# A change to a kernel

A Trainium2 kernel in Tile. Each change is traced through the code before it is run; then its result is given, and at the end why.

## The inputs

From the reference program:

~~~python
D_MODEL = 1024
BATCH = 1
SEQ = 512
DEPTH = 4
N_MIXERS = 3
EPS = 1e-6
N_POOL_LAYERS = (DEPTH + 2) // 3
N_GDN_LAYERS = (DEPTH + 1) // 3
N_MLA_LAYERS = DEPTH // 3
POOL_WIDTH = 2 * D_MODEL
POOL_WINDOWS = (2, 4, 8, 16)
POOL_GROUP = POOL_WIDTH // len(POOL_WINDOWS)
GDN_HEADS = 8
GDN_DK = 128
GDN_DV = 256
GDN_CONV = 4
GDN_CHUNK = 64
GDN_QK = GDN_HEADS * GDN_DK
GDN_V = GDN_HEADS * GDN_DV
GDN_CONV_CH = 2 * GDN_QK + GDN_V
GDN_IN = 2 * GDN_QK + 2 * GDN_V + 2 * GDN_HEADS
MLA_HEADS = 16
MLA_NOPE = 128
MLA_ROPE = 64
MLA_V = 128
MLA_Q_LORA = 768
MLA_KV_LORA = 512
MLA_QK = MLA_NOPE + MLA_ROPE
MLA_WIDTH = MLA_HEADS * MLA_V
MLA_IN = MLA_Q_LORA + MLA_KV_LORA + MLA_ROPE + MLA_WIDTH
ROPE_THETA = 10000.0
Q_BLOCK = 128
DEPTH_2 = 2
CHUNK = 64
QBLOCK = 128
MAX_STREAM_OFFSET = 4096
D_SSD = D_MODEL
SSD_HEADDIM = 64
SSD_HEADS = D_SSD // SSD_HEADDIM
SSD_GROUPS = 4
D_STATE = 128
SSD_CONV = 4
SSD_CHUNK = CHUNK
D_CONV = D_MODEL
CONF_KERNEL = 31
DIFF_HEADS = 8
def setup_inputs(seed=0):
    out = dict(first_inputs(seed))
    for name, value in second_inputs(seed + 1).items():
        if name != "x":
            out[name + "_2"] = value
    return out
def setup_inputs(seed=0):
    import zlib
    import numpy as np
    out = dict(_drawn_inputs(seed))
    spreads = {}
    factors = {'pool_scale': 3.197,
     'gdn_norm_g': 4.18,
     'mla_q_norm_g': 8.0,
     'mla_kv_norm_g': 8.0,
     'a_conv_b_2': 2.768,
     'a_d_skip_2': 2.899,
     'a_dw_b_2': 5.383,
     'a_ln_w_2': 4.267,
     'a_ln_b_2': 8.0,
     'c_q_norm_w_2': 5.064,
     'c_k_norm_w_2': 4.475,
     'c_lq1_2': 4.045,
     'c_lk1_2': 7.879,
     'c_lk2_2': 8.0,
     'c_subln_w_2': 3.91}
    for name, (base, spread) in spreads.items():
        noise = np.random.default_rng([zlib.crc32(name.encode()), seed]).standard_normal(out[name].shape)
        drawn = base * np.exp(spread * noise) if base else spread * noise
        out[name] = __import__('jax').numpy.asarray(drawn.astype(out[name].dtype))
    for name, factor in factors.items():
        out[name] = (out[name] * factor).astype(out[name].dtype)
    return out
~~~

## The kernel

This version passes the check below. Parts that the changes do not touch are left out, as marked.

~~~python
import itertools
import math
from contextlib import ExitStack
import numpy as np
import concourse.bass as bass
import concourse.tile as tile
from concourse import mybir
F32 = mybir.dt.float32
F32R = mybir.dt.float32r
I32 = mybir.dt.int32
AF = mybir.ActivationFunctionType
ALU = mybir.AluOpType
AX = mybir.AxisListType
PSUM = bass.MemoryType.PSUM
DRAM = bass.MemoryType.DRAM
P = 128
S = 512
D = 1024
NC = S // P
EPS = 1e-6
LN_EPS = 1e-5
NEG = -1e30
WINDOWS = (2, 4, 8, 16)
LAM_INIT = 0.8 - 0.6 * math.exp(-0.3)
TWO_PI = 2.0 * math.pi
# ... lines 26 to 28 left out
MAGIC = 12582912.0
def _slabs(w, c):
    k, m = w.shape
    return np.ascontiguousarray(
        w.reshape(k // P, P, m // c, c).transpose(2, 1, 0, 3)
    ).reshape(m // c, P, (k // P) * c)
def _slabs_k(w, c, kh):
    k, m = w.shape
    kt = k // P
    return np.ascontiguousarray(
        w.reshape(kt // kh, kh, P, m // c, c).transpose(3, 0, 2, 1, 4)
    ).reshape(m // c * (kt // kh), P, kh * c)
def _cols(v):
    return np.asarray(v).reshape(-1, P).T
# ... lines 43 to 72 left out
def _rope_perm():
    return np.concatenate([np.arange(0, 16), np.arange(32, 48), np.arange(16, 32), np.arange(48, 64)])
def _pack(parts):
    off, o = {}, 0
    for n, a in parts:
        off[n] = (o, a.shape[1])
        o += a.shape[1]
    return off, np.ascontiguousarray(np.concatenate([a for _, a in parts], 1))
def layout(x):
# ... lines 82 to 120 left out
    def rows(v, r0):
        z = np.zeros((P, 1), np.float32)
        z[r0 : r0 + v.size, 0] = v.reshape(-1)
        return z
    a["l4"] = np.concatenate([f["c_lq1_2"][0], f["c_lk1_2"][0], f["c_lq2_2"][0], f["c_lk2_2"][0]]).reshape(1, 256)
    parts = [
# ... lines 127 to 134 left out
        ("qn", _cols(np.tile(f["c_q_norm_w_2"][0], 2))), ("kn", _cols(np.tile(f["c_k_norm_w_2"][0], 2))),
# ... lines 136 to 142 left out
TAGS = {"h": 16, "y": 36, "t": 8, "c": 6, "sq": 2, "r": 1, "rope": 3}
BANKS = {"mm": 3, "a": 2, "b": 2, "c": 1}
def weave(units, chain, per):
    for u in units:
        u()
        for _ in range(per):
            if next(chain, 0) == 0:
                break
    for _ in chain:
        pass
def chained(*gens):
    for g in gens:
        yield from g
class Net:
    def __init__(self, ctx, tc, a, poff, coff):
        self.tc, self.nc, self.a = tc, tc.nc, a
        nc = self.nc
        self.cp = ctx.enter_context(tc.tile_pool(name="cp", bufs=1))
        self.wp = ctx.enter_context(tc.tile_pool(name="wp", bufs=3))
        self.bp = ctx.enter_context(tc.tile_pool(name="bp", bufs=1))
        self.sp = ctx.enter_context(tc.tile_pool(name="sp", bufs=2))
        self.dp = ctx.enter_context(tc.tile_pool(name="dp", bufs=1, space=DRAM))
        self.pm = ctx.enter_context(tc.tile_pool(name="pm", bufs=4, space=PSUM))
# ... lines 166 to 168 left out
        par = self.cp.tile([P, npar], F32, name="par")
        nc.scalar.dma_start(par, a["params"])
        self.x = [self.cp.tile([P, S], F32, name=f"x{i}") for i in range(8)]
        for i in range(8):
            nc.sync.dma_start(self.x[i], a["xt"][i])
        con = self.cp.tile([P, ncon], F32, name="con")
        nc.gpsimd.dma_start(con, a["consts"])
        self.par, self.poff, self.con, self.coff = par, poff, con, coff
        self.ones = self.cp.tile([P, P], F32, name="ones")
# ... lines 178 to 180 left out
    def p(self, name, i=0, n=1):
        o, _ = self.poff[name]
        return self.par[:, o + i : o + i + n]
    def c(self, name):
        o, n = self.coff[name]
        return self.con[:, o : o + n]
    def cb(self, v):
        if v not in self.bias:
            t = self.cp.tile([P, 1], F32, name=f"cb{len(self.bias)}")
            self.nc.vector.memset(t, v)
            self.bias[v] = t
        return self.bias[v]
    def big(self, tag, dt=F32, shape=None):
        self.n += 1
        return self.bp.tile(shape or [P, S], dt, tag=tag, name=f"{tag}_{self.n}", bufs=TAGS[tag])
    def small(self, shape, tag, bufs, dt=F32):
        self.n += 1
        return self.sp.tile(shape, dt, tag=tag, name=f"{tag}_{self.n}", bufs=bufs)
    def ps(self, tag="mm"):
        self.n += 1
        return self.pm.tile([P, S], F32, tag=tag, name=f"ps{tag}{self.n}", bufs=BANKS[tag])
    def split(self, src, tag="y"):
        nc = self.nc
        hi, lo = self.big(tag, F32R), self.big(tag, F32R)
        nc.scalar.copy(hi, src)
        nc.vector.tensor_tensor(lo, src, hi.bitcast(F32), op=ALU.subtract)
        return hi, lo
    def split_scaled(self, src, g, tag):
        nc = self.nc
        hi, lo = self.big(tag, F32R), self.big(tag, F32R)
        nc.scalar.mul(hi, src, g)
        nc.vector.scalar_tensor_tensor(lo, src, g, hi.bitcast(F32), op0=ALU.mult, op1=ALU.subtract)
        return hi, lo
    def load_w(self, slab, f):
        nc = self.nc
        self.n += 1
        n = self.n
        raw = self.wp.tile([P, 1024], F32, tag="raw", name=f"wr{n}", bufs=2)
        nc.sync.dma_start(raw[:, :f], slab)
        hi = self.wp.tile([P, 1024], F32R, tag="hi", name=f"wh{n}", bufs=3)
        lo = self.wp.tile([P, 1024], F32R, tag="lo", name=f"wl{n}", bufs=3)
        nc.scalar.copy(hi[:, :f], raw[:, :f])
        self.rest.tensor_tensor(lo[:, :f], raw[:, :f], hi[:, :f].bitcast(F32), op=ALU.subtract)
        return hi, lo
    def mm3(self, ps, w, x, start, stop):
        nc = self.nc
        (wh, wl), (xh, xl) = w, x
        nc.tensor.matmul(ps, wh, xh, start=start, stop=False)
        nc.tensor.matmul(ps, wh, xl, start=False, stop=False)
        nc.tensor.matmul(ps, wl, xh, start=False, stop=stop)
    def proj(self, slabs, h, kt, c=P):
        wv = [
            [w[:, : kt * c].rearrange("p (k c) -> p k c", k=kt) for w in self.load_w(s, kt * c)] for s in slabs
        ]
        nk = kt * len(slabs)
        m = min(c, P)
        out = []
        for j in range(max(c // P, 1)):
            ps = self.ps()
            for k in range(nk):
                hi, lo = wv[k // kt]
                sl = slice(j * m, j * m + m)
                self.mm3(ps[:m], (hi[:, k % kt, sl], lo[:, k % kt, sl]), h[k], k == 0, k == nk - 1)
            out.append(ps)
        return out
    def projn(self, slabs, h, kt, c, emit):
        ws = []
        for slab in slabs:
            hi, lo = self.load_w(slab, kt * c)
            ws.append([w[:, : kt * c].rearrange("p (k c) -> p k c", k=kt) for w in (hi, lo)])
        nk = kt * len(slabs)
        for tp in range(2):
            ps = self.ps()
            for t in range(2):
                tok = slice((2 * tp + t) * P, (2 * tp + t) * P + P)
                for g in range(nk):
                    hi, lo = ws[g // kt]
                    xh, xl = h[g]
                    self.mm3(
                        ps[:, t * c : t * c + c], (xh[:, tok], xl[:, tok]), (hi[:, g % kt], lo[:, g % kt]),
                        g == 0, g == nk - 1,
                    )
            for t in range(2):
                emit(2 * tp + t, ps[:, t * c : t * c + c])
    def log_exp(self):
        self.tc.keep_in_program_order(self.nc.scalar.preload_act_table_set("natural_log_exp_and_others"))
    def silus(self, items):
        info = mybir.DependencyInfo(mybir.DependencyClass.Sync, mybir.DependencyReason.DATA)
        for t, _, kw in items:
            i = self.nc.scalar.activation(t, t, AF.Silu, **kw)
            if t is not items[-1][0]:
                self.tc.add_manual_dep(i.ins, items[-1][1].ins.name, info, reason="one table load for the batch")
        self.log_exp()
    def sq_add(self, acc, ap, scale=1.0, eng=None, tag="sq"):
        nc = self.nc
        if acc is None:
            acc = [None, None]
        if acc[1] is not None:
            if acc[0] is None:
                acc[0] = acc[1]
            else:
                (eng or nc.gpsimd).tensor_tensor(acc[0], acc[0], acc[1], op=ALU.add)
        acc[1] = self.big(tag)
        nc.scalar.activation(acc[1], ap, AF.Square, scale=scale)
        return acc
    def sq_sum(self, acc, bank, fold=True, eng=None):
        nc = self.nc
        a, q = acc
        if fold and a is not None:
            (eng or nc.gpsimd).tensor_tensor(q, a, q, op=ALU.add)
            a = None
        ps = self.ps(bank)
        if a is not None:
            nc.tensor.matmul(ps, self.ones, a, start=True, stop=False)
        nc.tensor.matmul(ps, self.ones, q, start=a is None, stop=True)
        return ps
    def rsqrt(self, ps, scale, eps, mul=1.0, tag="c"):
        nc = self.nc
        r = self.big(tag)
        nc.scalar.activation(r, ps, AF.Ln, bias=self.cb(eps), scale=scale)
        if mul == 1.0:
            nc.scalar.activation(r, r, AF.Exp, scale=-0.5)
        else:
            nc.scalar.activation(r, r, AF.Exp, scale=-0.5, bias=self.cb(math.log(mul)))
        return r
    def prep(self, i, g):
        return self.split_scaled(self.x[i], g, "h")
    def begin(self, g, final=False):
        self.h, self.acc, self.acc2 = [], None, None
        for i in range(8):
            self.h.append(self.prep(i, g(i)))
            self.residual_sq(i, final)
    def residual_sq(self, i, final):
        self.acc = self.sq_add(self.acc, self.x[i])
        if final:
            self.acc2 = self.sq_add(self.acc2, self.x[i], scale=self.p("final", i), tag="t")
    def newton(self, r, v):
        nc = self.nc
        nc.vector.tensor_tensor(v, v, r, op=ALU.mult)
        nc.vector.tensor_tensor(v, v, r, op=ALU.mult)
        nc.vector.scalar_tensor_tensor(r, v, 1.5, r, op0=ALU.add, op1=ALU.mult)
    def norm_r(self):
        self.log_exp()
        return self.norm_of(self.sq_sum(self.acc, "c", fold=False), "r")
    def norm_of(self, ps, tag):
        v = self.big("c")
        self.nc.vector.tensor_scalar(v, ps, -0.5 / D, -0.5 * EPS, op0=ALU.mult, op1=ALU.add)
        r = self.rsqrt(ps, 1.0 / D, EPS, tag=tag)
        self.newton(r, v)
        return r
    def tok_sums(self, src, rhs, out):
        for c in range(NC):
            self.nc.tensor.matmul(out[:, c], src[:, c * P : c * P + P], rhs, start=True, stop=True)
    def tok_r(self, r):
        pt = self.transpose4(r, "b")
        rn = self.small([P, 4], "rn", 1)
        self.nc.vector.tensor_copy(rn, pt.rearrange("p (c d) -> p c d", c=4)[:, :, 0])
        return rn
    def tok_rsqrt(self, v, tag, bufs=1):
        nc = self.nc
        r = self.small(list(v.shape), tag, bufs)
        nc.scalar.activation(r, v, AF.Ln)
        nc.scalar.activation(r, r, AF.Exp, scale=-0.5)
        nc.vector.tensor_scalar(v, v, -0.5, None, op0=ALU.mult)
        self.newton(r, v)
        return r
    def tok_scale(self, ps, rn, n, mul, tag, bufs=1):
        nc = self.nc
        shape = list(ps.shape)
        rb = rn.unsqueeze(2).to_broadcast(shape)
        v = self.small(shape, tag + "v", bufs)
        nc.vector.tensor_tensor(v, ps, rb, op=ALU.mult)
        nc.vector.tensor_tensor(v, v, rb, op=ALU.mult)
        nc.vector.tensor_scalar(v, v, 1.0 / n, EPS, op0=ALU.mult, op1=ALU.add)
        q = self.tok_rsqrt(v, tag, bufs)
        nc.vector.scalar_tensor_tensor(q, q, mul, rb, op0=ALU.mult, op1=ALU.mult)
        return q
    def apply_norm(self, x, g, r):
        nc = self.nc
        t = self.big("c")
        nc.vector.scalar_tensor_tensor(t, x, g, r, op0=ALU.mult, op1=ALU.mult)
        return self.split(t)
    def out_units(self, slabs, y, g, early=(), final=False):
        self.h, self.acc, self.acc2 = [], None, None
        held = {}
        def run(m, ps, parts, k, last):
            for slab, kt, c0, cols in parts:
                hi, lo = [
                    w[:, : kt * cols].rearrange("p (k c) -> p k c", k=kt)[:, :, c0 : c0 + P]
                    for w in (self.load_w(slab, kt * cols) if type(slab) is not tuple else slab)
                ]
                for i in range(kt):
                    self.mm3(ps, (hi[:, i], lo[:, i]), y[k], k == 0, last and k == len(y) - 1)
                    k += 1
        def first(m, tag):
            held[m] = self.ps(tag)
            run(m, held[m], slabs(m)[:1], 0, False)
        def unit(m):
            if m in held:
                ps = held.pop(m)
                run(m, ps, slabs(m)[1:], slabs(m)[0][1], True)
            else:
                ps = self.ps()
                run(m, ps, slabs(m), 0, True)
            self.nc.vector.tensor_tensor(self.x[m], ps, self.x[m], op=ALU.add)
            if g is not None:
                self.h.append(self.prep(m, g(m)))
                self.residual_sq(m, final)
        return [lambda m=m, t=t: first(m, t) for m, t in enumerate(early)], [lambda m=m: unit(m) for m in range(8)]
    def two_slabs(self, name):
        return lambda m: [(self.a[name][2 * m + i], 8, 0, P) for i in range(2)]
    def scaled(self, ps, r, tag="t", n=P):
        t = self.big(tag)
        self.last = self.nc.vector.tensor_tensor(t[:n], ps[:n], r[:n], op=ALU.mult)
        return t
    def silu_unit(self, slab, r):
        (ps,) = self.proj([slab], self.h, 8)
        z = self.scaled(ps, r)
        self.nc.scalar.activation(z, z, AF.Silu)
        return z
# ... lines 401 to 447 left out
    def softplus(self, out, src, bias, r0, n):
        nc = self.nc
        sl = slice(r0, r0 + n)
        t, u = self.big("c"), self.big("c")
        nc.scalar.activation(t[sl], src[sl], AF.Abs, bias=bias[sl])
        nc.scalar.activation(t[sl], t[sl], AF.Exp, scale=-1.0)
        nc.scalar.activation(t[sl], t[sl], AF.Ln, bias=self.cb(1.0)[sl])
        nc.vector.tensor_scalar(u[sl], src[sl], bias[sl], 0.0, op0=ALU.add, op1=ALU.max)
        nc.vector.tensor_tensor(out, u[sl], t[sl], op=ALU.add)
    def transpose4(self, src, bank):
        ps = self.ps(bank)
        n = src.shape[0]
        for c in range(NC):
            self.nc.tensor.transpose(ps[:, c * n : (c + 1) * n], src[:, c * P : (c + 1) * P], self.c("ident")[:n, :n])
        return ps
    def cumsums(self, gn, nh):
        nc = self.nc
        ps = self.ps("b")
# ... lines 466 to 471 left out
        nc.tensor.matmul(v2, self.ones, gn, start=True, stop=True)
        last = self.small([P, 4, nh], "last", 1)
# ... lines 474 to 477 left out
        hi, lo = self.big("rope", F32R, [16, S]), self.big("rope", F32R, [16, S])
# ... lines 479 to 481 left out
    def row_bcast(self, h, nh, rows, bank):
        ps = self.ps(bank)
        sel = self.small([16, P], "selr", 2, F32R)
        self.nc.vector.tensor_copy(sel[:nh], self.c("ident")[:nh, h : h + 1].to_broadcast([nh, P]))
        self.nc.tensor.matmul(ps, sel[:nh], rows[0][:nh], start=True, stop=False)
        self.nc.tensor.matmul(ps, sel[:nh], rows[1][:nh], start=False, stop=True)
        return ps
    def decay_t(self, gb, cs, h, tag):
        nc = self.nc
        d = self.big(tag)
        for c in range(NC):
            sl = slice(c * P, c * P + P)
            nc.vector.scalar_tensor_tensor(
                d[:, sl], gb[:, sl], cs[:, c, h : h + 1], self.c("maskt"), op0=ALU.subtract, op1=ALU.add
            )
        nc.scalar.activation(d, d, AF.Exp)
        return d
    def gdn(self, gnext):
# ... lines 500 to 502 left out
        def conv_unit(ct, tag="t"):
            (ps,) = self.proj([a["gdn_in"][ct]], self.h, 8)
            return conv(ct, self.scaled(ps, r), tag)
        (ps,) = self.proj([a["gdn_ba"][0]], self.h, 8, 64)
# ... lines 507 to 516 left out
        pt = self.transpose4(ab, "b")
# ... lines 518 to 520 left out
        cs, last, rows = self.cumsums(abn[:, :, 32:40], 8)
# ... lines 522 to 527 left out
        nc.vector.tensor_tensor(kd, last, cs, op=ALU.subtract)
# ... lines 529 to 531 left out
        def k_unit(hd):
            sil[hd] = conv_unit(8 + hd, "y")
            if hd % 4 == 3:
                self.silus([sil[i] for i in range(hd - 3, hd + 1)])
                for i in range(hd - 3, hd + 1):
                    sil[i] = sil[i][0]
# ... lines 538 to 572 left out
        units = [lambda hd=hd: k_unit(hd) for hd in range(8)]
# ... lines 574 to 577 left out
        def head_units(hd):
            st = heads[hd] = {}
            items = []
            def conv_in(ct):
                items.append(conv_unit(ct))
            def gate(i):
                (ps,) = self.proj([a["gdn_in"][32 + hd * 2 + i]], self.h, 8)
                items.append((self.scaled(ps, r, "y"), self.last, {}))
                if i == 0:
                    return
                self.silus(items)
                st["q"], _, _, st["g0"], st["g1"] = [it[0] for it in items]
                st["v"] = [self.big("y", shape=[P, 2, 256]) for _ in range(2)]
                for k in range(2):
                    pt = self.transpose4(items[1 + k][0], "c")
                    for j in range(2):
                        nc.vector.tensor_tensor(
                            st["v"][j][:, :, k * P : k * P + P],
                            pt[:, j * 256 : j * 256 + 256].rearrange("p (c d) -> p c d", c=2),
                            sk[:, hd, 2 * j : 2 * j + 2].unsqueeze(2).to_broadcast([P, 2, P]), op=ALU.mult,
                        )
# ... lines 599 to 673 left out
        for _ in solve(0):
# ... lines 675 to 677 left out
        for hd in range(2, 8):
# ... lines 679 to 683 left out
    def inverse(self, grp, mt, xt):
        nc = self.nc
        B = 16
        R = B * 16 * P
        hs = range(grp * 4, grp * 4 + 4)
        def full(d):
            return d[: P * 16 * P].rearrange("(p h i) -> p h i", p=P, h=16)
        def diag(d):
            return (
                d.rearrange("(b r) -> b r", b=8)[:, :R]
                .rearrange("b (j h k) -> b h j k", j=B, h=16)[:, :, :, :B]
            )
        if grp == 0:
            self.d1 = self.dp.tile([8 * (R + B)], F32, tag="d1", name="d1")
            self.d2 = [self.dp.tile([8 * (R + B)], F32, tag=f"d2{s}", name=f"d2{s}") for s in range(2)]
# ... lines 699 to 703 left out
        for n, hd in enumerate(hs):
# ... lines 705 to 720 left out
        xs, xts = [self.big("y") for _ in hs], [self.big("y") for _ in hs]
# ... lines 722 to 732 left out
        def second(l, n, hd, t1):
            p3 = self.ps("b")
            for c in range(NC):
                sl = slice(c * P, c * P + P)
                nc.tensor.matmul(p3[:, sl], t1[:, sl], xts[n][:, sl], start=True, stop=True)
            if l < 2:
                p2 = self.ps("b")
                for c in range(NC):
                    sl = slice(c * P, c * P + P)
                    nc.tensor.matmul(p2[:, sl], xts[n][:, sl], t1[:, sl], start=True, stop=True)
                nc.vector.tensor_tensor(xs[n], xs[n], p2, op=ALU.subtract)
            nc.vector.tensor_tensor(xts[n], xts[n], p3, op=ALU.subtract)
# ... lines 745 to 764 left out
        for n, hd in enumerate(hs):
# ... lines 766 to 776 left out
        for out, q, add in ((sin, 0.0, 0.0), (cos, 0.25, math.pi / 2)):
# ... lines 778 to 790 left out
    def rope(self, src, cos, sin, mask, tag):
        nc = self.nc
        sh, t = self.big("c"), self.big(tag)
        nc.vector.stream_shuffle(sh, src, mask)
        nc.vector.tensor_tensor(sh, sh, sin, op=ALU.mult)
        nc.vector.tensor_tensor(t, src, cos, op=ALU.mult)
        nc.vector.tensor_tensor(t, t, sh, op=ALU.add)
        return t
    def softmax_rows(self, ps, n, scale):
        nc = self.nc
        st = self.small([P, 4], "smx", 8)
        nc.vector.tensor_reduce(st[:, 0:1], ps[:, :n], axis=AX.X, op=ALU.max, negate=True)
        nc.vector.tensor_scalar(st[:, 1:2], st[:, 0:1], scale, None, op0=ALU.mult)
        pr = self.big("c")
        nc.scalar.activation(pr[:, :n], ps[:, :n], AF.Exp, bias=st[:, 1:2], scale=scale, accum_out=st[:, 2:3])
        nc.vector.reciprocal(st[:, 3:4], st[:, 2:3])
        return pr, st[:, 3:4]
    def pv(self, ptile, vN, vsl):
        nc = self.nc
        po = self.ps("c")
        for kb in range(NC):
            nc.tensor.matmul(
                po[:, kb * P :], vN[kb][:, vsl], ptile[kb][:, kb * P :], start=kb == 0, stop=kb == NC - 1
            )
        return po
    def transpose_rows(self, pr, nb, qb, ptile):
        nc = self.nc
        pt = self.ps("b")
        for kb in range(nb):
            sl = slice(kb * P, kb * P + P)
            nc.tensor.transpose(pt[:, sl], pr[:, sl], self.c("ident"))
        for kb in range(nb):
            (nc.scalar.copy if kb % 2 == 0 else nc.vector.tensor_copy)(
                ptile[kb][:, qb * P : qb * P + P], pt[:, kb * P : kb * P + P]
            )
    def mla(self, gnext):
# ... lines 827 to 829 left out
        acc = None
# ... lines 831 to 833 left out
        for m in range(6):
            (ps,) = self.proj([a["mla_in"][m]], self.h, 8)
            acc = self.sq_add(acc, ps)
            cq.append(self.split_scaled(ps, self.p("qng", m), "y"))
        (acc, sq) = acc
        nc.gpsimd.tensor_tensor(sq, acc, sq, op=ALU.add)
        pn = self.ps("c")
        pn = pn[:, :4].rearrange("p (c n) -> p c n", c=4)
        self.tok_sums(sq, self.ones[:, 0:1], pn)
        qs = self.tok_scale(pn, self.tok_r(r), 768, 192.0**-0.5, "qs")
        acc = None
        for m in range(6, 10):
            (ps,) = self.proj([a["mla_in"][m]], self.h, 8)
            c.append(self.scaled(ps, r, "y"))
            acc = self.sq_add(acc, c[-1])
        rk = self.rsqrt(self.sq_sum(acc, "c"), 1.0 / 512, EPS)
        (ps,) = self.proj([a["mla_in"][10]], self.h, 8)
        kr = self.rope(self.scaled(ps, r), cos, sin, mask, "rope")
        for i in range(4):
            ckv.append(self.apply_norm(c[i], self.p("kvg", i), rk))
        sg = []
        for m in range(16):
            (ps,) = self.proj([a["mla_in"][11 + m]], self.h, 8)
            sg.append((self.scaled(ps, r, "y"), self.last, {}))
            if m % 8 == 7:
                self.silus(sg[m - 7 : m + 1])
        sg = [z[0] for z in sg]
        state = {"v": None}
        def units(hp, st):
            def v(vg):
                if vg == 0:
                    state["v"] = [self.big("h") for _ in range(4)]
                vN = state["v"]
                self.projn(
                    [a["mla_uv"][hp + vg]], ckv, 4, 256,
                    lambda t, ps: nc.scalar.copy(vN[t][:, vg * 256 : vg * 256 + 256], ps),
                )
            def q(i):
                (ps,) = self.proj([a["mla_uq"][hp * 3 + i]], cq, 6)
                t = self.big("t")
                nc.scalar.copy(t, ps)
                st["q"].append(self.rope(t, cos, sin, mask, "t") if i == 2 else t)
            def k():
                for ps in self.proj([a["mla_uk"][hp]], ckv, 4, 256):
                    t = self.big("t")
                    nc.scalar.copy(t, ps)
                    st["k"].append(t)
            st.update(q=[], k=[])
            us = [lambda: q(0), lambda: q(1), lambda: q(2), k]
            if hp % 2 == 0:
                us = us + [lambda: v(0), lambda: v(1)] if hp == 0 else [lambda: v(0), lambda: v(1)] + us
            return us
        def attend(hp, st, vN):
            q, k = st["q"], st["k"]
            for i in range(2):
                hd = hp * 2 + i
                rs = slice(i * 64, i * 64 + 64)
                pt = [self.big("h") for _ in range(4)]
                prev = None
                for qb in range(NC):
                    n = (qb + 1) * P
                    sl = slice(qb * P, n)
                    ps = self.ps("a")
                    nc.tensor.matmul(ps[:, :n], q[i][:, sl], k[i][:, :n], start=True, stop=False)
                    nc.tensor.matmul(ps[:, :n], q[2][rs, sl], kr[rs, :n], start=False, stop=True)
                    nc.vector.tensor_tensor(ps[:, sl], ps[:, sl], self.c("maskq"), op=ALU.add)
                    pr, rcp = self.softmax_rows(ps, n, qs[:, qb])
                    nc.vector.tensor_scalar(pr[:, :n], pr[:, :n], rcp, None, op0=ALU.mult)
                    if prev is not None:
                        self.transpose_rows(*prev)
                    prev = (pr, qb + 1, qb, pt)
                    yield 1
                self.transpose_rows(*prev)
                yield 1
                vs = slice((hd % 4) * P, (hd % 4) * P + P)
                po = self.pv(pt, vN, vs)
                nc.vector.tensor_tensor(sg[hd], po, sg[hd], op=ALU.mult)
                yield 1
        chain = iter(())
        for hp in range(8):
            st = {}
            us = units(hp, st)
            weave(us, chain, 12 // len(us) + 1)
            chain = attend(hp, st, state["v"])
        y = [self.split(z) for z in sg[:14]]
        early, rest = self.out_units(self.two_slabs("mla_out"), y, gnext, ["mm"] * 3)
        weave(early, chain, 4)
        y += [self.split(z) for z in sg[14:]]
        for u in rest:
            u()
    def final_begin(self):
        nc = self.nc
        r = self.norm_r()
        ps = self.sq_sum(self.acc2, "c", fold=False)
        t = self.big("c")
        nc.vector.tensor_tensor(t, r, r, op=ALU.mult)
        nc.vector.tensor_tensor(t, ps, t, op=ALU.mult)
        r2 = self.norm_of(t, "rope")
        nc.vector.tensor_tensor(r2, r2, r, op=ALU.mult)
        return r, r2
    def final_x(self, i, r):
        self.nc.vector.scalar_tensor_tensor(
            self.x[i], self.x[i], self.p("final", i), r, op0=ALU.mult, op1=ALU.mult
        )
    def even(self, gnext):
        nc, a = self.nc, self.a
        rf, r = self.final_begin()
        self.rest = nc.gpsimd
        W = lambda i: a["ssd_in"][i]
        u = []
        def plain(slab, tag="t"):
            (ps,) = self.proj([slab], self.h, 8)
            return self.scaled(ps, r, tag)
        zs = []
        def glu(t):
            v = plain(W(24 + t), "y")
            z = plain(W(32 + t))
            nc.scalar.activation(z, z, AF.Tanh, scale=0.5)
            nc.vector.scalar_tensor_tensor(v, z, 1.0, v, op0=ALU.add, op1=ALU.mult)
            zs.append(v)
        hdw = self.p("dw", 0, 31 * 8)
        nc.vector.tensor_scalar(hdw, hdw, 0.5, None, op0=ALU.mult)
        def dwconv():
            for t in range(8):
                acc = self.big("y")
                u.append(acc)
                dw = lambda k: hdw[:, k * 8 + t : k * 8 + t + 1]
                z = zs[t]
                nc.scalar.activation(acc, z, AF.Identity, scale=dw(30), bias=self.p("dwb", t))
                for k in range(30):
                    s = 30 - k
                    nc.vector.scalar_tensor_tensor(
                        acc[:, s:], z[:, : S - s], dw(k), acc[:, s:], op0=ALU.mult, op1=ALU.add
                    )
                    yield 1
        dwc = dwconv()
        def bg(n):
            for _ in range(n):
                next(dwc, 0)
        for t in range(8):
            glu(t)
            if t:
                bg(8)
            self.final_x(t, rf)
        self.log_exp()
        (ps,) = self.proj([a["ssd_dt"][0]], self.h, 8, 16)
        pd = self.scaled(ps, r, n=16)
        ab = self.big("t", shape=[64, S])
        nc.vector.memset(ab, 0.0)
        self.softplus(ab[0:16], pd, self.p("sdtb"), 0, 16)
        ea = self.small([P, 1], "ea", 1)
        nc.scalar.activation(ea, self.p("salog"), AF.Exp)
        nc.vector.tensor_scalar(ab[32:48], ab[0:16], ea[0:16], -1.0, op0=ALU.mult, op1=ALU.mult)
        pt = self.transpose4(ab, "b")
        abn = self.small([P, 4, 64], "abn", 1)
        nc.vector.tensor_copy(abn, pt[:, :256].rearrange("p (c i) -> p c i", c=4))
        cs, last, rows = self.cumsums(abn[:, :, 32:48], 16)
        el = self.small([P, 4, 16], "e0", 1)
        nc.scalar.activation(el, last, AF.Exp)
        ds = self.small([P, 4, 16], "e1", 1)
        nc.vector.tensor_tensor(ds, last, cs, op=ALU.subtract)
        nc.scalar.activation(ds, ds, AF.Exp)
        dtn = abn[:, :, 0:16]
        def xbc(ct):
            t = plain(W(8 + ct))
            return self.conv4(t, lambda k: self.p("aconv", k * 16 + ct), self.p("aconvb", ct))
        y = []
        def group_units(g, st):
            def za(i):
                z = plain(W(2 * g + i))
                return z, self.last, {}
            def f(name, fn):
                def go():
                    st[name] = fn()
                    if name == "z1":
                        self.silus(list(st.values()))
                        for k in st:
                            st[k] = st[k][0]
                return go
            return [
                f("b", lambda: xbc(8 + g)), f("c", lambda: xbc(12 + g)), f("x0", lambda: xbc(2 * g)),
                f("x1", lambda: xbc(2 * g + 1)), f("z0", lambda: za(0)), f("z1", lambda: za(1)),
            ]
        def ssd(g, st):
            bT, cT, xs, za = st["b"], st["c"], [st["x0"], st["x1"]], [st["z0"], st["z1"]]
            pt = self.transpose4(bT, "c")
            bN = self.big("c")
            nc.scalar.copy(bN, pt)
            xd = [self.big("y", shape=[P, 2, 256]) for _ in range(2)]
            xdd = [self.big("y", shape=[P, 2, 256]) for _ in range(2)]
            for i in range(2):
                pt = self.transpose4(xs[i], "c")
                hs = slice(4 * g + 2 * i, 4 * g + 2 * i + 2)
                for c in range(NC):
                    o = xd[c // 2][:, c % 2, i * P : i * P + P].rearrange("p (h d) -> p h d", h=2)
                    o2 = xdd[c // 2][:, c % 2, i * P : i * P + P].rearrange("p (h d) -> p h d", h=2)
                    nc.vector.tensor_tensor(
                        o, pt[:, c * P : c * P + P].rearrange("p (h d) -> p h d", h=2),
                        dtn[:, c, hs].unsqueeze(2).to_broadcast([P, 2, 64]), op=ALU.mult,
                    )
                    nc.gpsimd.tensor_tensor(o2, o, ds[:, c, hs].unsqueeze(2).to_broadcast([P, 2, 64]), op=ALU.mult)
            yield 1
            states = []
            for c in range(NC - 1):
# ... lines 1038 to 1040 left out
                if c == 0:
                    nc.vector.tensor_copy(s2, pS[:, :256])
                else:
                    nc.vector.tensor_tensor(
                        s2.rearrange("p (h d) -> p h d", h=4), states[-1].rearrange("p (h d) -> p h d", h=4),
                        el[:, c, 4 * g : 4 * g + 4].unsqueeze(2).to_broadcast([P, 4, 64]), op=ALU.mult,
                    )
                    nc.vector.tensor_tensor(s2, pS[:, :256], s2, op=ALU.add)
                states.append(s2)
            pc = self.ps("c")
            for c in range(NC):
                sl = slice(c * P, c * P + P)
                nc.tensor.matmul(pc[:, sl], bT[:, sl], cT[:, sl], start=True, stop=True)
            cb = self.big("c")
            nc.scalar.copy(cb, pc)
            yield 1
            for i in range(2):
                po = self.ps("a")
                for hh in range(2):
                    hd = 4 * g + 2 * i + hh
                    gb = self.row_bcast(hd, 16, rows, "b")
                    w = self.decay_t(gb, cs, hd, "c")
                    nc.vector.tensor_tensor(w, w, cb, op=ALU.mult)
                    ce = self.big("c")
                    nc.scalar.activation(ce, gb, AF.Exp)
                    nc.gpsimd.tensor_tensor(ce, ce, cT, op=ALU.mult)
                    yield 1
                    rs = slice(hh * 64, hh * 64 + 64)
                    xsl = slice(i * P + hh * 64, i * P + hh * 64 + 64)
                    for c in range(NC):
                        sl = slice(c * P, c * P + P)
                        nc.tensor.matmul(po[rs, sl], xd[c // 2][:, c % 2, xsl], w[:, sl], start=True, stop=c == 0)
                        if c > 0:
                            nc.tensor.matmul(po[rs, sl], states[c - 1][:, xsl], ce[:, sl], start=False, stop=True)
                    yield 1
                nc.vector.scalar_tensor_tensor(
                    xs[i], xs[i], self.p("dskip", 2 * g + i), po, op0=ALU.mult, op1=ALU.add
                )
                nc.gpsimd.tensor_tensor(xs[i], xs[i], za[i], op=ALU.mult)
            acc = None
            for i in range(2):
                acc = self.sq_add(acc, xs[i])
            rg = self.rsqrt(self.sq_sum(acc, "c"), 1.0 / 256, EPS)
            for i in range(2):
                y.append(self.apply_norm(xs[i], self.p("ssdn", 2 * g + i), rg))
            yield 1
        chain = iter(())
        for g in range(4):
            st = {}
            us = group_units(g, st)
            def with_bg(f):
                f()
                bg(5)
            weave([lambda f=f: with_bg(f) for f in us], chain, 2)
            chain = ssd(g, st)
        zb = []
        def zb_unit(t):
            zb.append((plain(W(40 + t), "y"), self.last, {}))
            bg(8)
            if t == 7:
                self.silus(zb)
        weave([lambda t=t: zb_unit(t) for t in range(8)], chain, 2)
        for _ in dwc:
            pass
        early, rest = self.out_units(self.two_slabs("ssd_out"), y, gnext, ["mm"] * 3 + ["a"] * 2 + ["b"] * 2)
        self.rest = nc.gpsimd
        for f in early:
            f()
        acc = self.big("sq")
        nc.gpsimd.tensor_tensor(acc, u[0], u[1], op=ALU.add)
        for t in range(2, 7):
            nc.gpsimd.tensor_tensor(acc, acc, u[t], op=ALU.add)
        ps = self.ps("c")
        nc.tensor.matmul(ps, self.ones, acc, start=True, stop=False)
        nc.tensor.matmul(ps, self.ones, u[7], start=False, stop=True)
        acc = None
        for t in range(8):
            nc.vector.scalar_tensor_tensor(u[t], ps, -1.0 / D, u[t], op0=ALU.mult, op1=ALU.add)
            acc = self.sq_add(acc, u[t])
        rl = self.rsqrt(self.sq_sum(acc, "c", fold=False), 1.0 / D, LN_EPS)
        for t in range(8):
            nc.vector.tensor_tensor(u[t], u[t], rl, op=ALU.mult)
            nc.scalar.activation(u[t], u[t], AF.Silu, scale=self.p("lnw", t), bias=self.p("lnb", t))
            nc.vector.tensor_tensor(u[t], u[t], zb[t][0], op=ALU.mult)
            y.append(self.split(u[t]))
        self.rest = nc.vector
        for f in rest:
            f()
    def odd(self):
        nc, a = self.nc, self.a
        r = self.norm_r()
        rn = self.tok_r(r)
        cos, sin = self.rope_tables("pos2", "drope")
        mask = list(range(8, 16)) + list(range(8)) + list(range(16, 32))
        l4 = self.big("c", shape=[P, 4, 64])
        nc.gpsimd.dma_start(l4.rearrange("p a b -> p (a b)"), a["l4"].to_broadcast([P, 256]))
        pr = self.big("c", shape=[P, 2, 64])
        lm = self.small([P, 4], "lam", 1)
        for i in range(2):
            nc.vector.tensor_tensor(pr[:, i], l4[:, 2 * i], l4[:, 2 * i + 1], op=ALU.mult)
            nc.vector.tensor_reduce(lm[:, i : i + 1], pr[:, i], axis=AX.X, op=ALU.add)
        nc.scalar.activation(lm[:, 0:2], lm[:, 0:2], AF.Exp)
        nc.vector.tensor_tensor(lm[:, 2:3], lm[:, 1:2], lm[:, 0:1], op=ALU.subtract)
        nc.vector.tensor_scalar(lm[:, 2:3], lm[:, 2:3], -LAM_INIT, None, op0=ALU.add)
        nlam = lm[:, 2:3]
        def key(m):
            (ps,) = self.proj([a["dif_in"][m]], self.h, 8)
            t = self.scaled(ps, r)
            (_, sq) = self.sq_add(None, t)
            p2 = self.ps("c")
            nc.tensor.matmul(p2, self.c("b64"), sq, start=True, stop=True)
            rr = self.rsqrt(p2, 1.0 / 64, EPS, tag="t")
            nc.vector.scalar_tensor_tensor(t, t, self.p("kn"), rr, op0=ALU.mult, op1=ALU.mult)
            return self.rope(t, cos, sin, mask, "t")
        def query(m):
            (ps,) = self.proj([a["dif_in"][m]], self.h, 8)
            t = self.big("t")
            nc.scalar.mul(t, ps, self.p("qn"))
            (_, sq) = self.sq_add(None, ps)
            pn = self.ps("c")[:, :8].rearrange("p (c n) -> p c n", c=4)
            self.tok_sums(sq, self.c("b64")[:, 0:P:64], pn)
            qs = self.tok_scale(pn, rn, 64, 64.0**-0.5, "qs2", 2)
            return self.rope(t, cos, sin, mask, "t"), qs
        y = []
        state = {}
        def units(hd, st):
            def v(vg):
                if vg == 0:
                    state["v"] = [self.big("y") for _ in range(4)]
                vN = state["v"]
                self.projn(
                    [a["dif_v"][(hd // 2 + vg) * 2 + i] for i in range(2)], self.h, 4, 256,
                    lambda t, ps: nc.scalar.mul(vN[t][:, vg * 256 : vg * 256 + 256], ps, rn[:, t : t + 1]),
                )
            def f(name, fn):
                def go():
                    st[name] = fn()
                return go
            def gate(i):
                (ps,) = self.proj([a["dif_in"][16 + hd + i]], self.h, 8)
                state["g"].append((self.scaled(ps, r, "y"), self.last, {}))
                if i == 3:
                    self.silus(state["g"])
            us = [
                f("q", lambda: query(hd)), f("k", lambda: key(8 + hd)),
            ]
            if hd % 4 == 0:
                state["g"] = []
                us = [lambda: v(0), lambda: v(1)] + [lambda i=i: gate(i) for i in range(4)] + us
            return us
        def attend(hd, st, vN, sg):
            (q, qs), k = st["q"], st["k"]
            pt = [self.big("y") for _ in range(4)]
            prev = None
            for qb in range(NC):
                n = (qb + 1) * P
                sl = slice(qb * P, n)
                pm = []
                for m in range(2):
                    rs = slice(m * 64, m * 64 + 64)
                    ps = self.ps("a")
                    nc.tensor.matmul(ps[:, :n], q[rs, sl], k[rs, :n], start=True, stop=True)
                    nc.vector.memset(ps[0:64, n - 64 : n], NEG)
                    pm.append(self.softmax_rows(ps, n, qs[:, qb, m : m + 1]))
                (p0, r0), (p1, r1) = pm
                nc.vector.tensor_scalar(p1[:, :n], p1[:, :n], r1, nlam, op0=ALU.mult, op1=ALU.mult)
                nc.vector.scalar_tensor_tensor(p0[:, :n], p0[:, :n], r0, p1[:, :n], op0=ALU.mult, op1=ALU.add)
                if prev is not None:
                    self.transpose_rows(*prev)
                prev = (p0, qb + 1, qb, pt)
                yield 1
            self.transpose_rows(*prev)
            yield 1
            vs = slice((hd % 4) * P, (hd % 4) * P + P)
            po = self.pv(pt, vN, vs)
            ro = self.rsqrt(self.sq_sum(self.sq_add(None, po), "b"), 1.0 / P, EPS, mul=1.0 - LAM_INIT)
            t = self.big("c")
            nc.vector.scalar_tensor_tensor(t, po, self.p("subln"), ro, op0=ALU.mult, op1=ALU.mult)
            nc.vector.tensor_tensor(t, t, sg, op=ALU.mult)
            y.append(self.split(t))
            yield 1
        chain = iter(())
        for hd in range(8):
            st = {}
            weave(units(hd, st), chain, 2)
            chain = attend(hd, st, state["v"], state["g"][hd % 4][0])
        last = [self.load_w(a["dif_out2"], D)]
        def slabs(m):
            return [(a["dif_out"][m], 7, 0, P), (last[0], 1, m * P, D)]
        early, rest = self.out_units(slabs, y, None, ["mm"] * 3)
        weave(early, chain, 4)
        for u in rest:
            u()
LAYERS = ("p0", "g1", "m2", "p3", "e", "o")
def body(tc, a, out, poff, coff, layers=LAYERS):
    with ExitStack() as ctx:
        net = Net(ctx, tc, a, poff, coff)
        gfa = net.small([P, 8], "gfa", 1)
        tc.nc.vector.tensor_tensor(gfa, net.p("final", 0, 8), net.p("anorm", 0, 8), op=ALU.mult)
        gains = {
            "e": lambda i: gfa[:, i : i + 1], "o": lambda i: net.p("cnorm", i), None: None,
        }
        for l in range(4):
            gains[LAYERS[l]] = lambda i, l=l: net.p("norm", l * 8 + i)
        net.begin(gains[layers[0]], layers[0] == "e")
        for n, l in enumerate(layers):
            g = gains[layers[n + 1] if n + 1 < len(layers) else None]
            if l[0] == "p":
                net.pool(int(l[1]) // 3, g)
            elif l[0] == "g":
                net.gdn(g)
            elif l[0] == "m":
                net.mla(g)
            elif l == "e":
                net.even(g)
            elif l == "o":
                net.odd()
        for i in range(8):
            tc.nc.sync.dma_start(out[i], net.x[i])
def kernel(**inputs):
    import concourse.bacc as _bacc
    from concourse.bass_utils import run_bass_kernel_spmd as _run
    arrays, poff, coff = layout(inputs)
    nc = _bacc.Bacc("TRN2", target_bir_lowering=False, num_devices=1)
    aps, feed = {}, {}
    for name, v in arrays.items():
        feed[f"in_{name}_dram"] = v
        aps[name] = nc.dram_tensor(f"in_{name}_dram", v.shape, mybir.dt.from_np(v.dtype), kind="ExternalInput").ap()
    out = nc.dram_tensor("out_0_dram", (8, P, S), F32, kind="ExternalOutput").ap()
# ... lines 1270 to 1275 left out
~~~

## The check

Each version is built for the chip and then run in the instruction-level simulator with its race detector on. The run must end, and the outputs must be finite and agree with the reference within bounds. A version can fail by a data race, a semaphore race, a deadlock, NaN or inf, wrong values, a read of memory that it has not written, or a refusal by the build. The simulator fills memory that was never written with NaN and refuses most reads of bytes that still belong to an earlier tile. Tile gives a tile its slot at its first write; tiles of one tag take their slots in the order in which the code first writes them, while other ready work may be reordered; a deadlock over slots is found when the kernel is built.

## Change 1, to the kernel above

~~~diff
--- before.py
+++ after.py
@@ -966,6 +966,12 @@
                         acc[:, s:], z[:, : S - s], dw(k), acc[:, s:], op0=ALU.mult, op1=ALU.add
                     )
                     yield 1
+                if t == 1:
+                    usum.append(self.big("y"))
+                    nc.gpsimd.tensor_tensor(usum[0], u[0], u[1], op=ALU.add)
+                elif 1 < t < 7:
+                    nc.gpsimd.tensor_tensor(usum[0], usum[0], u[t], op=ALU.add)
+        usum = []
         dwc = dwconv()
         def bg(n):
             for _ in range(n):
@@ -1063,7 +1069,7 @@
                     nc.vector.tensor_tensor(w, w, cb, op=ALU.mult)
                     ce = self.big("c")
                     nc.scalar.activation(ce, gb, AF.Exp)
-                    nc.gpsimd.tensor_tensor(ce, ce, cT, op=ALU.mult)
+                    nc.vector.tensor_tensor(ce, ce, cT, op=ALU.mult)
                     yield 1
                     rs = slice(hh * 64, hh * 64 + 64)
                     xsl = slice(i * P + hh * 64, i * P + hh * 64 + 64)
@@ -1076,11 +1082,11 @@
                 nc.vector.scalar_tensor_tensor(
                     xs[i], xs[i], self.p("dskip", 2 * g + i), po, op0=ALU.mult, op1=ALU.add
                 )
-                nc.gpsimd.tensor_tensor(xs[i], xs[i], za[i], op=ALU.mult)
+                nc.vector.tensor_tensor(xs[i], xs[i], za[i], op=ALU.mult)
             acc = None
             for i in range(2):
                 acc = self.sq_add(acc, xs[i])
-            rg = self.rsqrt(self.sq_sum(acc, "c"), 1.0 / 256, EPS)
+            rg = self.rsqrt(self.sq_sum(acc, "c", eng=nc.vector), 1.0 / 256, EPS)
             for i in range(2):
                 y.append(self.apply_norm(xs[i], self.p("ssdn", 2 * g + i), rg))
             yield 1
@@ -1106,18 +1112,17 @@
         self.rest = nc.gpsimd
         for f in early:
             f()
-        acc = self.big("sq")
-        nc.gpsimd.tensor_tensor(acc, u[0], u[1], op=ALU.add)
-        for t in range(2, 7):
-            nc.gpsimd.tensor_tensor(acc, acc, u[t], op=ALU.add)
         ps = self.ps("c")
-        nc.tensor.matmul(ps, self.ones, acc, start=True, stop=False)
+        nc.tensor.matmul(ps, self.ones, usum[0], start=True, stop=False)
         nc.tensor.matmul(ps, self.ones, u[7], start=False, stop=True)
-        acc = None
+        mu = self.big("c")
+        nc.scalar.mul(mu, ps, 1.0 / D)
+        ps = self.ps("c")
         for t in range(8):
-            nc.vector.scalar_tensor_tensor(u[t], ps, -1.0 / D, u[t], op0=ALU.mult, op1=ALU.add)
-            acc = self.sq_add(acc, u[t])
-        rl = self.rsqrt(self.sq_sum(acc, "c", fold=False), 1.0 / D, LN_EPS)
+            nc.vector.tensor_tensor(u[t], u[t], mu, op=ALU.subtract)
+            (_, sq) = self.sq_add(None, u[t], tag="c")
+            nc.tensor.matmul(ps, self.ones, sq, start=t == 0, stop=t == 7)
+        rl = self.rsqrt(ps, 1.0 / D, LN_EPS)
         for t in range(8):
             nc.vector.tensor_tensor(u[t], u[t], rl, op=ALU.mult)
             nc.scalar.activation(u[t], u[t], AF.Silu, scale=self.p("lnw", t), bias=self.p("lnb", t))
@@ -1164,31 +1169,26 @@
         y = []
         state = {}
         def units(hd, st):
-            def v(vg):
-                if vg == 0:
-                    state["v"] = [self.big("y") for _ in range(4)]
-                vN = state["v"]
+            def v():
+                vN = state["v"] = [self.big("y", shape=[P, 2, 256]) for _ in range(2)]
                 self.projn(
-                    [a["dif_v"][(hd // 2 + vg) * 2 + i] for i in range(2)], self.h, 4, 256,
-                    lambda t, ps: nc.scalar.mul(vN[t][:, vg * 256 : vg * 256 + 256], ps, rn[:, t : t + 1]),
+                    [a["dif_v"][hd + i] for i in range(2)], self.h, 4, 256,
+                    lambda t, ps: nc.scalar.mul(vN[t // 2][:, t % 2], ps, rn[:, t : t + 1]),
                 )
+            def gate(i):
+                if i == 0:
+                    state["g"] = []
+                (ps,) = self.proj([a["dif_in"][15 + hd + i]], self.h, 8)
+                state["g"].append((self.scaled(ps, r, "y"), self.last, {}))
+                if i == 1:
+                    self.silus(state["g"])
             def f(name, fn):
                 def go():
                     st[name] = fn()
                 return go
-            def gate(i):
-                (ps,) = self.proj([a["dif_in"][16 + hd + i]], self.h, 8)
-                state["g"].append((self.scaled(ps, r, "y"), self.last, {}))
-                if i == 3:
-                    self.silus(state["g"])
-            us = [
-                f("q", lambda: query(hd)), f("k", lambda: key(8 + hd)),
-            ]
-            if hd % 4 == 0:
-                state["g"] = []
-                us = [lambda: v(0), lambda: v(1)] + [lambda i=i: gate(i) for i in range(4)] + us
-            return us
-        def attend(hd, st, vN, sg):
+            us = [f("q", lambda: query(hd)), f("k", lambda: key(8 + hd))]
+            return ([v] if hd % 2 == 0 else [lambda: gate(0), lambda: gate(1)]) + us
+        def attend(hd, st, vN):
             (q, qs), k = st["q"], st["k"]
             pt = [self.big("y") for _ in range(4)]
             prev = None
@@ -1211,19 +1211,20 @@
                 yield 1
             self.transpose_rows(*prev)
             yield 1
-            vs = slice((hd % 4) * P, (hd % 4) * P + P)
-            po = self.pv(pt, vN, vs)
+            vs = slice((hd % 2) * P, (hd % 2) * P + P)
+            po = self.pv(pt, [vN[t // 2][:, t % 2] for t in range(4)], vs)
             ro = self.rsqrt(self.sq_sum(self.sq_add(None, po), "b"), 1.0 / P, EPS, mul=1.0 - LAM_INIT)
             t = self.big("c")
             nc.vector.scalar_tensor_tensor(t, po, self.p("subln"), ro, op0=ALU.mult, op1=ALU.mult)
-            nc.vector.tensor_tensor(t, t, sg, op=ALU.mult)
+            nc.vector.tensor_tensor(t, t, state["g"][hd % 2][0], op=ALU.mult)
             y.append(self.split(t))
             yield 1
         chain = iter(())
         for hd in range(8):
             st = {}
-            weave(units(hd, st), chain, 2)
-            chain = attend(hd, st, state["v"], state["g"][hd % 4][0])
+            us = units(hd, st)
+            weave(us, chain, 7 // len(us) + 1)
+            chain = attend(hd, st, state["v"])
         last = [self.load_w(a["dif_out2"], D)]
         def slabs(m):
             return [(a["dif_out"][m], 7, 0, P), (last[0], 1, m * P, D)]
~~~

### Trace

1. Hunks in order.
- `dwconv`: new list `usum` and one new tile of tag "y" (36 slots). GpSimd adds u[0..6] as each convolution ends. `usum = []` stands before `dwc = dwconv()`.
- `ssd`: the `ce * cT` and `xs[i] * za[i]` products, and the fold in `sq_sum`, move from GpSimd to VectorE.
- Layer-norm tail: the "sq" tile `acc` goes. `mu` takes tag "c" (6 slots), a second `ps("c")` (1 bank) is added, squares take tag "c", and eight matmuls accumulate.
- `odd` units: `v` runs once per even head into two [P, 2, 256] tiles. `gate` runs on odd heads, two at a time, at slab `15 + hd + i`.
- `attend`: `vs` uses `hd % 2`, and `state["g"]` is read late. Weave step is `7 // len(us) + 1`.

2. Is the sum complete? After the 30 yields of t=1, resumption allocates `usum[0]` and adds u[0]+u[1]. t=2 adds u[2], t=4 adds u[4], t=6 adds u[6], and t=7 matches neither branch. Yields available: glu 7·8=56, groups 24·5=120, `zb_unit` 8·8=64, total 240 = 8·30. t=6 finishes on the 211th resumption, inside `zb_unit(4)` (216). `for _ in dwc` drains the remainder. The later pair `usum[0]`, `u[7]` covers all eight. Both additions use SBUF operands, legal for GpSimd, and each `u` operand has been written by the vector loop before it.

3. Can the extra "y" tile exhaust 36 slots? During the convolutions, u plus unread zs is (t+1)+(8-t)=9, and `usum` makes 10. When `zb` starts, groups 0 to 2 have left 3·2·2=12 split tiles, giving 22. `ssd(3)` holds xd and xdd, 4, giving 26. `ssd` yields 1+1+8+1=11 times; the weave gives it 2 steps per zb unit. At `zb_unit(4)`, five zb tiles give 31. The tag of `s2` is in the omitted lines. Even if its three tiles were "y", that would be 34. By `zb_unit(5)` ten yields have passed, and the tenth follows the last matmul that reads xd or states, so those tiles release without needing any later "y". The four final splits then reach 10+12+6+4=32, and two more zb tiles give 34. No cycle follows from these counts.

4. Could the first-write order of "y" block? `usum[0]` is created on the 61st resumption, in the first unit of group 0. Its first write needs u[0] and u[1] only, which need zs[0] and zs[1]. Later "y" tiles wait behind it, but none feeds it. The wait runs one way.

5. Engine moves in `ssd`. `ce` is written by a ScalarE Exp from `gb`, then multiplied in place on VectorE and read by matmul. Those are RAW and WAW edges that Tile tracks across engines. `xs[i]` is written by VectorE and then multiplied by VectorE; the Trainium skill's VectorE page warns that DRAIN does not make a same-engine read safe, so this rests on Tile generating the semaphore, which its dependency hook does. `sq_sum(..., eng=nc.vector)` adds two SBUF squares; after two calls `acc` is [sq0, sq1], so both exist. All inputs start at partition 0, leaving no quadrant mismatch.

6. Tail PSUM. `early` holds mm 3, a 2, b 2, which is 7 banks. The mean uses the only "c" bank. `nc.scalar.mul(mu, ps, 1.0 / D)` reads it, after which the second `ps("c")` takes that slot at its first matmul. That matmul needs a square, which needs `u[0] - mu`, which needs the read of the first `ps`: no loop. For t=0, `start=True`; t=3 has neither flag; t=7 has `stop=True`. No other group opens in that bank × quadrant between, so the clearing rule in the Trainium skill's PSUM page is satisfied.

7. Tail "c" slots and values. `mu` occupies one, leaving five for squares; each square is released by its own matmul. `rl` follows after `mu`'s last use at t=7. `sq_add(None, ...)` returns [None, sq], so the unpacking fits. The variance is sum(square)/D with LN_EPS, as before, and subtracting mean·1 equals the old `-1.0 / D` multiply-add up to rounding.

8. Tail "y": 16 group splits + 8 zb + 8 u = 32, with `usum` gone after its matmul. Each trip adds two splits, 34, then u[t] and zb[t] retire. It fits.

9. `v` indices. Old slabs for hd=0 were 0,1 and 2,3; for hd=4, 4,5 and 6,7. New: hd=0 → 0,1; hd=2 → 2,3; hd=4 → 4,5; hd=6 → 6,7. Token tile t lands in `vN[t // 2][:, t % 2]`, a [P,256] view filled for t=0..3. `vs` is 0:128 or 128:256, in bounds and the same head order. Both tiles are wholly written.

10. Does `attend` see the proper value tile? `attend(hd, st, state["v"])` binds at creation. attend(1) keeps hd=0's tiles while weave 2 runs `v()`; attend(3) keeps hd=2's. Correct binding.

11. Gates. hd=1 takes slabs 16,17, hd=3 18,19, hd=7 22,23. Is head 0's gate ready when read? Weave 1 has four units, per=7//4+1=2. After gate(0), two yields; after gate(1) with `silus`, four; after query, six, and only the segment leading to yield 6 reads `state["g"][0]`. So the list is already the new, activated one. attend(1) in weave 2 (three units, per=3) reads g[1] before weave 3's gate(0) resets the list. attend(7) runs with `early` and reads g[1], slab 23. The middle case hd=4 reads g[0] during weave 5, slab 20, matching the old mapping.

12. Does the silu manual edge cycle? Silu of gate 0 waits for gate 1's `scaled`, whose slot does not depend on that silu. Odd-layer "y" residency near the end is 14 splits, 2 values, 2 gates, 4 pt plus a few, below 36. Tags "t" and "qs2" still overlap only two consecutive heads, because `weave` drains its chain.

13. The riskiest new access is the late lookup of `state["g"][hd % 2]`, closed by `if i == 1: self.silus(...)` running before yield 6 in odd weaves. Next is the added "y" tile, bounded by step 3. No fault was found; the forecast is a pass, with residual doubt from hidden `ssd` and `conv4` lines.

Verdict before the run: it passes the check (chance of passing: 88 in 100).

### Result

The version passed the check.

## Why change 1 passed

A near version deadlocked:

~~~text
DeadlockException: Deadlock detected!
Tile selr_2324_15016 (needed by I-15017, InstTensorCopy from kernel.py::485) is waiting for a slot of tag 'selr' of pool 'sp' (bufs=2); all of that tag's slots are held by selr_2307_14883, selr_2315_14948.
Tile sq_2271_14714 (needed by I-14715, InstActivation from kernel.py::284) is waiting for a slot of tag 'sq' of pool 'bp' (bufs=2); all of that tag's slots are held by sq_2193_14085, sq_2270_14712.
[cut]
~~~

From that version to this one:

~~~diff
--- before.py
+++ after.py
@@ -968,5 +968,5 @@
                     yield 1
                 if t == 1:
-                    usum.append(self.big("sq"))
+                    usum.append(self.big("y"))
                     nc.gpsimd.tensor_tensor(usum[0], u[0], u[1], op=ALU.add)
                 elif 1 < t < 7:
~~~

The place where this could most easily break is the running sum's slot. `usum[0]` is first written after the second convolution, in group 0's first unit. It is last read by `nc.tensor.matmul(ps, self.ones, usum[0], start=True, stop=False)`, after every `ssd` group. The line that keeps this right is `usum.append(self.big("y"))`: the tag has 36 slots, and the printed lines do not fill them while the sum is live.

The near version differs only in `self.big("sq")`, a tag of two slots. Each `ssd` group calls `sq_add` twice, and `sq_sum` then folds with `tensor_tensor(q, a, q, ...)`, so both squares must be live together. With one slot pinned by the sum, the second square can never be written.

The message fits: `sq_2271_14714`, an activation, waits while `sq_2193_14085` and `sq_2270_14712` hold the tag. The numbers 2270 and 2271 are consecutive, as one group's two squares would be. `sq_2193` is likely `usum[0]`, which the message does not name. The `selr` wait is likely knock-on.

The rule comes from the code (`"sq": 2`) and the message: a tile that outlives a loop takes a slot from every user of its tag. In the kernel before the change, `acc = self.big("sq")` was allocated only after all groups had finished.

On a chip. No chip run of this version is shown, and a pass in the simulator leaves that open.

The trace in hindsight. The forecast was right. Step 3 decided it: it counts the long-lived tile in "y" as 10 at the convolutions, 31 at the fifth `zb` unit and 34 at the peak, all below 36. The recount agrees, as do 240 resumptions in step 2, 11 `ssd` yields, and the six-yield argument for the gates in step 11. 

Step 5 saw that both squares exist at the fold but never set that against the two "sq" slots. Step 13 ranked the late `state["g"]` lookup above the sum's slot, though the near run shows the slot choice as a real edge. Step 3 assumed a tag for `s2`, whose line is left out, and covered the worse case. The result settles the doubts over `conv4` and `ssd` slots for this build.

To carry over. When an accumulator is moved earlier so that it lives across a loop, subtract its slot from its tag and check that the tag still covers the most tiles any step in the loop needs live at once, here two squares for the fold in `sq_sum`.
